# A change to a kernel

A Trainium2 kernel in raw Bass. Each change is traced through the code before it is run; then its result is given, and at the end why.

## The inputs

From the reference program:

~~~python
D_MODEL = 1024
BATCH = 1
SEQ = 256
DEPTH = 4
GRID_W = 64
CTX_LEN = 256
N_MIXERS = 3
EPS = 1e-6
NEG_INF = -1e30
ROPE_BASE = 10000.0
ADA_STD = 0.02
A_HEADS = 16
A_KV_HEADS = 4
A_HEAD_DIM = 64
A_WINDOW = 128
A_BLOCK = 128
A_WIDTH = A_HEADS * A_HEAD_DIM
A_KV_WIDTH = A_KV_HEADS * A_HEAD_DIM
A_IN = 2 * A_WIDTH + 2 * A_KV_WIDTH
B_HEADS = 8
B_NOPE = 128
B_ROPE = 64
B_VDIM = 128
B_Q_RANK = 256
B_KV_RANK = 128
B_BLOCK = 128
B_WIDTH = B_HEADS * B_VDIM
B_IN = B_Q_RANK + B_KV_RANK + B_ROPE + B_WIDTH
C_HEADS = 4
C_QK_DIM = 128
C_V_DIM = 256
C_QK_WIDTH = C_HEADS * C_QK_DIM
C_WIDTH = C_HEADS * C_V_DIM
C_CONV = 5
C_CHUNK = 128
C_IN = 2 * C_QK_WIDTH + 3 * C_WIDTH + 4 * C_HEADS
F_BIAS = 3.0
DEPTH_2 = 1
ATTN_HEADS = 8
ATTN_HD = 64
ATTN_WIDTH = ATTN_HEADS * ATTN_HD
DILATED_PATTERNS = ((128, 1), (512, 4), (2048, 16))
ATTN_BLOCK = 128
DN_HEADS = 4
DN_KD = 128
DN_VD = 128
DN_QK_WIDTH = DN_HEADS * DN_KD
DN_V_WIDTH = DN_HEADS * DN_VD
CONV_K = 4
DN_CHUNK = 64
def setup_inputs(seed=0):
    out = dict(first_inputs(seed))
    for name, value in second_inputs(seed + 1).items():
        if name != "x":
            out[name + "_2"] = value
    return out
def setup_inputs(seed=0):
    import zlib
    import numpy as np
    out = dict(_drawn_inputs(seed))
    spreads = {}
    factors = {'l0_sink': 8.0,
     'l1_g_qa': 3.266,
     'l3_sink': 8.0,
     'norm1_w_2': 4.444,
     'dt_bias_2': 4.01,
     'dn_norm_w_2': 7.798,
     'b_router_2': 64.0,
     'b1_2': 64.0,
     'b2_2': 64.0,
     'norm2_w_2': 8.0}
    for name, (base, spread) in spreads.items():
        noise = np.random.default_rng([zlib.crc32(name.encode()), seed]).standard_normal(out[name].shape)
        drawn = base * np.exp(spread * noise) if base else spread * noise
        out[name] = jnp.asarray(drawn.astype(out[name].dtype))
    for name, factor in factors.items():
        out[name] = (out[name] * factor).astype(out[name].dtype)
    return out
~~~

## The kernel

This version passes the check below. Parts that the changes do not touch are left out, as marked.

~~~python
from contextlib import ExitStack
import concourse.bass as bass
from concourse import mybir
F32 = mybir.dt.float32
I32 = mybir.dt.int32
U32 = mybir.dt.uint32
ALU = mybir.AluOpType
ACT = mybir.ActivationFunctionType
AX = mybir.AxisListType.X
P = 128
D = 1024
KT = D // P
LAT = 256
CTX = 256
TOK = LAT + CTX
TT = TOK // P
# ... lines 17 to 22 left out
        self.sem, self.base = sem, 0
    def at(self, n):
        return self.base + n
    def passed(self, n):
        self.base += n
class Chain:
    def __init__(self, sem):
        self.sem, self.n = sem, 0
# ... lines 31 to 33 left out
    def link(self, eng, ins):
        self.add(ins)
        eng.wait_ge(self.sem, self.n)
class WeightStream:
# ... lines 38 to 40 left out
    def add(self, name, w, cuts=None):
        self.first[name] = len(self.chunks)
        rows, cols = w.shape
# ... lines 44 to 101 left out
    at, n = {}, 0
    for k, v in tabs.items():
        at[k] = (n, n + v.shape[1])
        n += v.shape[1]
    return np.concatenate([np.asarray(v, np.float32) for v in tabs.values()], 1), at
# ... lines 107 to 115 left out
def layers_and_experts_kernel(nc, t, consts_at, out):
    ctx = ExitStack()
    with ctx:
        def sb(name, shape, dt=F32):
            return ctx.enter_context(nc.sbuf_tensor(name, shape, dt))
        def sem(name):
            return Signal(ctx.enter_context(nc.semaphore(name)))
        XT = sb("XT", [P, KT, TOK])
        HT = sb("HT", [P, KT, TOK])
        RING_N = SLOTS * KT * CH
        ARENA_N = 22656
        BIG = sb("BIG", [P, RING_N + ARENA_N])
        PW = sb("PW", [P, 4096])
        n_const = consts_at["partition"][1]
        CONST = sb("CONST", [P, n_const])
        COLS = sb("COLS", [P, 3, P])
# ... lines 132 to 145 left out
            def take(self, *shape):
                n = 1
                for s in shape:
                    n *= s
                v = BIG[:, RING_N + self.at:RING_N + self.at + n]
                self.at += n
                assert self.at <= ARENA_N, self.at
                names = "abcd"[:len(shape)]
                return v.rearrange(f"p ({' '.join(names)}) -> p {' '.join(names)}",
                                   **dict(zip(names, shape))) if len(shape) > 1 else v
        YT = BIG[:, RING_N:RING_N + KT * TOK].rearrange("p (k t) -> p k t", k=KT)
        SQ = BIG[:, RING_N + KT * TOK:RING_N + 2 * KT * TOK].rearrange("p (k t) -> p k t", k=KT)
        PS = ctx.enter_context(nc.psum_tensor("PS", [P, 8, 512], F32))
# ... lines 159 to 161 left out
        ident, ones = const("ident"), const("ones")
# ... lines 163 to 165 left out
        for r, rows in enumerate(VECTOR_ROWS):
            n = 0
            for name, k in rows:
                col_at[name] = (r, n, n + k)
                n += k
        def col(name):
            r, a, b = col_at[name]
            return COLS[:, r, a:b]
# ... lines 174 to 199 left out
        ws.add("w_in_2", t["w_in_2"][:, 1536:3072])
        for part in (slice(3584, 3592), slice(0, 1536), slice(3072, 3584)):
            ws.add("w_in_2_rest", t["w_in_2"][:, part])
        ws.add("w_out_2", t["w_out_2"])
        ws.first["end"] = len(ws.chunks)
        BESIDE = {0: [(0, 4), (0, 5)] + [(1, c) for c in range(6)], 1: [(2, c) for c in range(6)], 2: [(3, c) for c in range(6)] + [(4, c) for c in range(8, 12)],
                  3: [(4, c) for c in range(8)]}
# ... lines 207 to 213 stand in the diff
        S = {n: sem(n) for n in names}
        def at(name, n):
            return S[name].sem, S[name].at(n)
        def tile_signals(ends):
            said, n = [], 0
            for chunk in ends:
                n += chunk is None
                said.append(at("tile_ready", n) if chunk is None else (chunk_used.sem, chunk + 1))
            return said, n
        class Modulations:
            def __init__(self, job, rows, bank, sizes, early=0, places=None, before=0):
                self.job, self.rows, self.bank = job, rows, bank
# ... lines 226 to 236 left out
            def load(self, sp, j):
                l, c = self.job[j]
                if j >= 2:
                    sp.wait_ge(*at("early_summed", j - 1))
# ... lines 241 to 243 left out
            def sum_rows(self, dve, a, b):
                for x in range(a, b):
                    j, k = x // KT, x % KT
                    two = self.job[j][0] < 4
                    if k == 0:
                        dve.wait_ge(*at(f"early_loaded{j % 2}", 32 * (j // 2 + 1)))
                        if j >= 3:
                            dve.wait_ge(*at("early_reduced", j - 2))
                    for h in range(2) if two else [k % 2]:
# ... lines 253 to 259 left out
                        if k == KT - 1 and h == 1:
                            ins.then_inc(S["early_summed"].sem, 1)
# ... lines 262 to 264 left out
            def reduce(self, pe, j):
                pe.wait_ge(*at("early_summed", j + 1))
# ... lines 267 to 273 left out
                ins.then_inc(S["early_reduced"].sem, 1)
# ... lines 275 to 278 left out
            def multiply(self, pe, j):
                chunk, (b, m) = self.ring(j), self.place(j)
                ws.wait(pe, chunk)
                if m == 0 and b >= 1:
                    pe.wait_ge(*at("columns_taken", self.before + b))
# ... lines 284 to 291 left out
            def copy(self, act, b):
                if self.last(b) < self.early:
                    act.wait_ge(*at("early_reduced", self.early))
                else:
                    act.wait_ge(chunk_used.sem, self.ring(self.last(b)) + 1)
                nc.scalar.copy(self.rows, self.sums()).then_inc(S["rows_copied"].sem, 1)
# ... lines 298 to 305 left out
            def take(self, dve, b):
                dve.wait_ge(*at("columns_ready", self.before + b + 1))
                first, end = self.starts[b], self.starts[b + 1]
                turned = self.sums()[:, 0:12 * self.size(b)].rearrange("p (q h m s) -> p q m h s", q=2, h=2, m=self.size(b))
                j = first
                while j < end:
                    l, c = self.job[j]
                    n = 1
                    while j + n < end and self.job[j + n] == (l, c + n):
                        n += 1
                    s = slice(2, 3) if l == 4 else slice(0, 2)
                    bias = col("b_ada_2" if l == 4 else f"l{l}_b_ada")[:, 4 * c:4 * (c + n)].rearrange("p (m h q) -> p q m h", h=2, q=2)
                    dst = modulation(l)[:, 4 * c:4 * (c + n), :].rearrange("p (m h q) s -> p q m h s", h=2, q=2)
                    for q in range(2):
                        ins = nc.vector.tensor_tensor(dst[:, q], turned[:, q, j - first:j - first + n, :, s],
                                                      bias[:, q].unsqueeze(3).to_broadcast([P, n, 2, s.stop - s.start]), ALU.add)
                        if j + n < end or q == 0:
                            dve_chain.add(ins)
                    j += n
                ins.then_inc(S["columns_taken"].sem, 1)
# ... lines 326 to 339 left out
            def passed(self):
                for n in ("rows_copied", "columns_ready", "columns_taken"):
                    S[n].passed(self.batches)
                for n in ("early_summed", "early_reduced"):
                    S[n].passed(self.early)
                for n in ("early_loaded0", "early_loaded1"):
                    S[n].passed(16 * self.early)
# ... lines 347 to 351 left out
        LATENT, CONTEXT, ALL = slice(0, LAT), slice(LAT, TOK), slice(0, TOK)
        def square(act, k, tok, sq):
            nc.scalar.activation(sq[:, k, tok], XT[:, k, tok], ACT.Square).then_inc(S["squares_ready"].sem, 1)
        def sum_squares(pe, tok, sums, sq):
            for k in range(KT):
                pe.wait_ge(*at("squares_ready", k + 1))
                ins = nc.tensor.matmul(sums, ones, sq[:, k, tok], start=(k == 0), stop=(k == KT - 1))
            ins.then_inc(S["square_sum_ready"].sem, 1)
        def add_squares(pool, tok):
            for k in range(1, KT):
                pool.wait_ge(*at("squares_ready", k + 1))
# ... lines 363 to 365 left out
            ins.then_inc(S["squares_added"].sem, 1)
        def add_halves(dve, tok):
            dve.wait_ge(*at("squares_ready", KT))
            nc.vector.tensor_tensor(SQ[:, 0:4, tok], SQ[:, 0:4, tok], SQ[:, 4:KT, tok], ALU.add).then_inc(S["squares_added"].sem, 1)
        def sum_halves(pe, tok, sums):
            pe.wait_ge(*at("squares_added", 1))
            for k in range(4):
                ins = nc.tensor.matmul(sums, ones, SQ[:, k, tok], start=(k == 0), stop=(k == 3))
            ins.then_inc(S["square_sum_ready"].sem, 1)
        def sum_added(pe, tok, sums):
            pe.wait_ge(*at("squares_added", 1))
            nc.tensor.matmul(sums, ones, SQ[:, 0, tok], start=True, stop=True).then_inc(S["square_sum_ready"].sem, 1)
        def root(act, sums, tok, nth=0):
            act.wait_ge(*at("square_sum_ready", nth + 1))
            nc.scalar.activation(RMS[:, tok], sums, ACT.Sqrt, bias=const("eps"), scale=1.0 / D).then_inc(S["rms_ready"].sem, 1)
        def inverse(dve, tok, nth=0):
            dve.wait_ge(*at("rms_ready", nth + 1))
            dve_chain.link(dve, nc.vector.reciprocal(RSTD[:, tok], RMS[:, tok]))
        def residual(dve, tok):
            for k in range(KT):
                dve_chain.link(dve, nc.vector.tensor_tensor(YT[:, k, tok], YT[:, k, tok], RSTD[:, tok], ALU.mult))
                nc.vector.tensor_tensor(XT[:, k, tok], YT[:, k, tok], XT[:, k, tok], ALU.add).then_inc(S["residual_ready"].sem, 1)
        def norm_gain(dve, l, g_pre, streams, part=0, a=0, b=KT):
            m = modulation(l)[:, 3 * KT * part:, :]
            dve_chain.link(dve, nc.vector.scalar_tensor_tensor(GAIN[:, a:b, 0:streams], m[:, KT + a:KT + b, :], 1.0,
                                                               col(g_pre)[:, a:b].unsqueeze(2).to_broadcast([P, b - a, streams]),
                                                               ALU.add, ALU.mult))
        def norm_rows(dve, tok, rows=range(KT)):
            for k in rows:
                nc.vector.tensor_tensor(HT[:, k, tok], XT[:, k, tok], RSTD[:, tok], ALU.mult).then_inc(S["normed_ready"].sem, 1)
        def modulate_rows(act, l, s, tok, nth=0, part=0, rows=range(KT)):
            for k in rows:
# ... lines 398 to 400 left out
        def norm_vector(dve, l, g_pre, streams, part=0):
            norm_gain(dve, l, g_pre, streams, part)
            for tok in (LATENT, CONTEXT)[:streams]:
                norm_rows(dve, tok)
        def norm_scalar(act, l, streams, part=0):
            for s, tok in enumerate((LATENT, CONTEXT)[:streams]):
                modulate_rows(act, l, s, tok, nth=s, part=part)
        def context_vector(dve):
# ... lines 409 to 412 left out
            norm_rows(dve, CONTEXT)
        def context_scalar(act, l, evict=None):
            root(act, PS[:, 6, 0:LAT], CONTEXT)
            for k in range(KT):
                act.wait_ge(*at("residual_ready", k + 1))
                square(act, k, CONTEXT, SQ)
# ... lines 419 to 426 left out
        def first_tiles(pe, pending, tiles, product):
            if pending:
                nc.tensor.matmul(PS[:, 6, 0:LAT], ones, SQ[:, 0, CONTEXT], start=True, stop=True).then_inc(
                    S["square_sum_ready"].sem, 1)
            for s, tok in enumerate((LATENT, CONTEXT)):
# ... lines 432 to 442 left out
                            ins.then_inc(done[0], 1)
        def norm_passed(streams, pending=False):
            S["normed_ready"].passed(KT if pending else KT * streams)
            S["h_ready"].passed(KT if pending else KT * streams)
            if pending:
                S["residual_ready"].passed(KT)
                S["squares_ready"].passed(KT)
                S["squares_added"].passed(1)
# ... lines 451 to 467 stand in the diff
                sp.dma_start(BC[:], t["broadcast_row"].partition_broadcast(P)).then_inc(S["late_loaded"].sem, 16)
                sp.dma_start(CONST[:, early:], t["consts"][:, early:]).then_inc(S["late_loaded"].sem, 16)
            @block.gpsimd
            def _(pool):
                nc.gpsimd.memset(COND[:], 0.0).then_inc(S["a_ready"].sem, 1)
                pool_chain.link(pool, nc.gpsimd.memset(UNIT[:], 0.0))
# ... lines 474 to 499 stand in the diff
                    mods.multiply(pe, j)
                mods.turn(pe, 0)
            @block.scalar
# ... lines 503 to 536 stand in the diff
            tiles = [(s, m) for s in range(streams) for m in range(KT)]
            done, n_plain = tile_signals([first + m // 4 if s == streams - 1 and m % 4 == 3 else None for s, m in tiles])
            beside = streams == 2
            with nc.Block() as block:
                @block.sync
                def _(sp):
                    ws.load_until(sp, first + 2)
                @block.gpsimd
# ... lines 545 to 548 left out
                def _(pe):
                    def sum_tiles():
                        pe.wait_ge(*at("c_ready", 1))
                        nc.tensor.matmul(PS[:, 4, 0:LAT], ones, SQ[:, 0, LATENT], start=True, stop=True).then_inc(
                            S["square_sum_ready"].sem, 1)
                    for j, (s, m) in enumerate(tiles):
# ... lines 555 to 567 left out
                    if not beside:
                        sum_tiles()
                        sum_squares(pe, LATENT, PS[:, 5, 0:LAT], SQ)
                @block.scalar
                def _(act):
                    def squares():
                        for k in range(KT):
                            act.wait_ge(*at("residual_ready", k + 1))
                            square(act, k, LATENT, SQ)
                    act.wait_ge(*at("b_ready", 1))
                    for j, (s, m) in enumerate(tiles):
                        act.wait_ge(*done[j])
                        tok = slice(s * LAT, (s + 1) * LAT)
                        nc.scalar.activation(SQ[:, m, tok], PS[:, j % 4, 0:LAT], ACT.Square).then_inc(S["a_ready"].sem, 1)
# ... lines 582 to 585 left out
                        if (s, m) == (1, 2):
                            squares()
                        if (s, m) == (1, 4):
                            root(act, PS[:, 5, 0:LAT], LATENT, 1)
                        if (s, m) in ((1, 5), (1, 6)):
                            modulate_rows(act, l + 1, 0, LATENT, rows=range(4 * (m - 5), 4 * (m - 4)))
                    if not beside:
                        root(act, PS[:, 4, 0:LAT], LATENT)
                        squares()
                        root(act, PS[:, 5, 0:LAT], LATENT, 1)
                @block.vector
                def _(dve):
                    def sum_tiles(s):
# ... lines 599 to 604 left out
                        ins.then_inc(S["c_ready"].sem, 1)
# ... lines 606 to 632 left out
        def project_out_by_tokens(l, ot):
            first = ws.first[f"l{l}_w_out"]
            done, n_plain = tile_signals([first + m // 4 if m % 4 == 3 else None for m in range(KT)])
            with nc.Block() as block:
# ... lines 637 to 640 left out
                def _(pool):
                    for k in range(1, KT):
                        pool.wait_ge(*at("squares_ready", k + 1))
# ... lines 644 to 646 left out
                    ins.then_inc(S["squares_added"].sem, 1)
                @block.tensor
                def _(pe):
# ... lines 650 to 665 left out
                    pe.wait_ge(*at("squares_added", 1))
                    sum_by_tokens(3, HT[:, 0, CONTEXT])
                    pe.wait_ge(*at("c_ready", 1))
# ... lines 669 to 672 left out
                    sum_by_tokens(1, YT[:, 0, CONTEXT], YT[:, KT - 1, CONTEXT]).then_inc(S["square_sum_ready"].sem, 1)
                @block.scalar
                def _(act):
                    for k in range(KT):
                        nc.scalar.activation(HT[:, k, CONTEXT], XT[:, k, LATENT], ACT.Square).then_inc(S["squares_ready"].sem, 1)
                    act.wait_ge(*at("b_ready", 1))
                    for m in range(KT):
# ... lines 680 to 682 left out
                        nc.scalar.activation(SQ[:, m, CONTEXT], out_m, ACT.Square, scale=gate_m).then_inc(S["a_ready"].sem, 1)
# ... lines 684 to 686 left out
                def _(dve):
# ... lines 688 to 690 left out
                    for m in range(KT):
# ... lines 692 to 697 left out
                        nc.vector.tensor_tensor(YT[:, m, CONTEXT], YT[:, m, LATENT], XT[:, m, LATENT], ALU.mult).then_inc(S["d_ready"].sem, 1)
                        if 0 < m < KT - 1:
                            dve.wait_ge(*at("d_ready", m + 1))
                            ins = nc.vector.tensor_tensor(YT[:, 0, CONTEXT], YT[:, 0, CONTEXT], YT[:, m, CONTEXT], ALU.add)
                            if m == KT - 2:
                                ins.then_inc(S["c_ready"].sem, 1)
# ... lines 704 to 719 left out
        def attention(units, scale, score, value, mask_of, sink, gate, together=True, mods=None, parts=1):
# ... lines 721 to 734 left out
            with nc.Block() as block:
# ... lines 736 to 788 left out
                def _(act):
# ... lines 790 to 802 left out
                    def copies(i):
# ... lines 804 to 806 left out
                        for h in range(2):
                            act.wait_ge(*at("probs_turned", 2 * i + h + 1))
                            nc.scalar.copy(turned[:, i % 2, h, 0:n], PS[:, 4 + h, 0:n]).then_inc(S["turned_copied"].sem, 1)
# ... lines 810 to 880 left out
        def window_layer(i, need_ctx):
# ... lines 882 to 888 left out
            rows = a.take(256)
# ... lines 890 to 906 left out
            with nc.Block() as block:
# ... lines 908 to 929 left out
                def _(pe):
# ... lines 931 to 948 left out
                    else:
                        pe.wait_ge(*at("first_loaded", 16))
# ... lines 951 to 959 left out
                        pe.wait_ge(*at("late_loaded", 32))
                    for j, (kind, m, c, x, tok) in enumerate(tiles):
# ... lines 962 to 979 left out
                        if j in reduced_behind:
                            for x in range(2):
                                mods.reduce(pe, 2 * reduced_behind.index(j) + x)
                @block.scalar
                def _(act):
                    def rows_scalar(act, rows):
                        for k in rows:
                            for s, tok in enumerate((LATENT, CONTEXT)):
                                modulate_rows(act, i, s, tok, rows=[k])
                    def evict(j):
                        kind, m, c, x, tok = tiles[j]
                        act.wait_ge(*done[j])
                        if kind == "z" and m == 0 and not pending:
                            act.wait_ge(*at("early_summed", 2))
# ... lines 994 to 998 left out
                    else:
                        rows_scalar(act, range(4))
                        mods_high.copy(act, 0)
                        rows_scalar(act, range(4, KT))
                    for j in range(4 if pending else 0, len(tiles)):
                        evict(j)
                        if j == reduced_behind[-1]:
                            mods.copy(act, 0)
                @block.vector
                def _(dve):
# ... lines 1009 to 1016 stand in the diff
                        norm_rows(dve, ALL, range(4, KT))
                        dve.wait_ge(*at("late_loaded", 32))
                    x = sums_beside[0]
                    mods.sum_rows(dve, 0, x)
                    for n, j in enumerate(roped):
                        kind, m, _, _, _ = tiles[j]
                        dve.wait_ge(*at("tile_taken", j + 1))
                        rope_turn(dve, (qt if kind == "q" else kt_)[:, m, :], n, tmp)
# ... lines 1025 to 1035 left out
            else:
                S["normed_ready"].passed(KT)
                S["h_ready"].passed(2 * KT)
                S["late_loaded"].passed(32)
                S["first_loaded"].passed(16)
# ... lines 1041 to 1067 left out
        def latent_layer():
            heads, nope, rot, rank_q, rank_kv = 8, 128, 64, 256, 128
            a = Arena()
            qn, qr, kn = a.take(heads, TOK), a.take(heads // 2, TOK), a.take(heads, TOK)
            kpe, v, zt = a.take(TOK), a.take(TT, heads * P), a.take(8, TOK)
            lowrank, sq, tmp = a.take(3, TOK), a.take(3, TOK), a.take(LAT)
# ... lines 1074 to 1087 left out
            with nc.Block() as block:
# ... lines 1089 to 1172 left out
                def _(act):
                    context_scalar(act, 1)
                    for j, (kind, m, c) in enumerate(tiles):
# ... lines 1176 to 1180 left out
                            nc.scalar.activation(sq[:, m, :], o, ACT.Square).then_inc(S["a_ready"].sem, 1)
                        if kind == "z" and m == 4:
# ... lines 1183 to 1185 left out
                            act.wait_ge(*at("early_summed", 2))
                        if (kind, m) in (("kn", 0), ("v", 0)):
                            act.wait_ge(*at("early_summed", 5 if kind == "kn" else 6))
                        if kind == "z" and m == 6:
                            act.wait_ge(*at("rstd_ready", 2))
                        if (kind, m) == ("qn", 0):
                            act.wait_ge(*at("early_summed", 4))
# ... lines 1193 to 1255 left out
        def memory_layer():
            H, DV = 4, 256
# ... lines 1258 to 1273 left out
            def take(*shape):
                n = 1
                for x in shape:
                    n *= x
                v = SM[:, small[0]:small[0] + n]
                small[0] += n
                names = "abcd"[:len(shape)]
                return v if len(shape) == 1 else v.rearrange(f"p ({' '.join(names)}) -> p {' '.join(names)}",
                                                             **dict(zip(names, shape)))
# ... lines 1283 to 1299 left out
            with nc.Block() as block:
# ... lines 1301 to 1322 left out
                    nc.gpsimd.memset(raw[:, :, :, LAT + 2:LAT + 4], 0.0).then_inc(S["a_ready"].sem, 1)
                    nc.gpsimd.memset(va[:, :, :, DV:DV + 1], 1.0)
                @block.tensor
                def _(pe):
# ... lines 1327 to 1354 left out
                    pe.wait_ge(*at("columns_taken", 1))
                    pe.wait_ge(*at("c_ready", 4))
# ... lines 1357 to 1367 left out
                def _(act):
                    context_scalar(act, 2)
                    for j, (kind, m, c) in enumerate(tiles):
                        act.wait_ge(*done[j])
                        o = PS[:, j if j < 6 else j % 4, :]
                        if kind == "g":
                            nc.scalar.copy(quarters, o).then_inc(S["e_ready"].sem, 1)
# ... lines 1375 to 1388 left out
                    for n in range(TT):
                        act.wait_ge(*at("transposed", n + 1))
                        nc.scalar.copy(ktok[:, n, :, :], PS[:, 4 + n, :].rearrange("p (h d) -> p h d", h=H)).then_inc(
                            S["d_ready"].sem, 1)
                @block.vector
                def _(dve):
# ... lines 1395 to 1410 left out
                    for m in range(4, 8):
                        dve.wait_ge(*at("scaled_ready", m + 1))
                        nc.vector.tensor_scalar(qk[:, m, :], qk[:, m, :], P ** -0.5, None, ALU.mult).then_inc(S["c_ready"].sem, 1)
# ... lines 1414 to 1437 left out
            with nc.Block() as block:
# ... lines 1439 to 1442 left out
                def _(pe):
# ... lines 1444 to 1449 left out
                    nc.tensor.matmul(PS[:, 0, 32:64], ones, f, start=True, stop=True).then_inc(S["c_ready"].sem, 1)
# ... lines 1451 to 1466 left out
                def _(act):
                    act.wait_ge(*at("a_ready", 1))
                    act_chain.add(nc.scalar.activation(flat(ex), flat(t1), ACT.Exp, scale=-1.0))
                    act.wait_ge(act_chain.sem, act_chain.n)
# ... lines 1471 to 1484 left out
                def _(dve):
                    ig, fg = gates[:, :, :, 0, :], gates[:, :, :, 1, :]
                    tt, ts = nc.vector.tensor_tensor, nc.vector.tensor_scalar
                    nc.vector.scalar_tensor_tensor(t1, fg, -1.0, fg, ALU.mult, ALU.max).then_inc(S["a_ready"].sem, 1)
# ... lines 1489 to 1491 left out
                    dve.wait_ge(*at("c_ready", 1))
# ... lines 1493 to 1557 left out
            with nc.Block() as block:
# ... lines 1559 to 1562 left out
                def _(pe):
# ... lines 1564 to 1578 left out
                    for i, (j, d, h) in enumerate(units):
# ... lines 1580 to 1582 left out
                        if j < 3:
                            s = upto(i, "state")
                            pe.wait_ge(*at("b_ready", s + 1))
                            if s >= 1:
                                pe.wait_ge(*at("c_ready", s))
# ... lines 1588 to 1603 left out
                        nc.tensor.transpose(PS[:, 6, 0:P], sq[:, i % 2, :], ident).then_inc(S["probs_turned"].sem, 1)
# ... lines 1605 to 1608 left out
                def _(act):
# ... lines 1610 to 1617 left out
                    for i, (j, d, h) in enumerate(units):
# ... lines 1619 to 1621 left out
                        if j < 3:
# ... lines 1623 to 1626 left out
                            nc.scalar.activation(added, PS[:, 2, 0:DV + 1], ACT.Copy, scale=flat(gain)[:, c:c + 1]).then_inc(
                                S["c_ready"].sem, 1)
# ... lines 1629 to 1690 left out
                                                       accum_out=flat(rs)[:, c:c + 1]).then_inc(S["a_ready"].sem, 1)
# ... lines 1692 to 1725 left out
            squares = PW[:].rearrange("p (n h v) -> p n h v", n=TT, h=H)
# ... lines 1727 to 1736 left out
                        nc.vector.tensor_tensor(x, x, og[:, n, :], ALU.mult).then_inc(S["a_ready"].sem, 1)
# ... lines 1738 to 1762 left out
                        square_piece(3, h, squares[:, 3, h, :]).then_inc(S["squares_ready"].sem, 1)
# ... lines 1764 to 1769 left out
                            nc.scalar.activation(gated(n, h), gated(n, h), ACT.Copy, scale=rr[:, c:c + 1]).then_inc(S["c_ready"].sem, 1)
# ... lines 1771 to 1805 left out
        def hybrid_mixer():
            H = 4
# ... lines 1808 to 1816 left out
            def take(*shape):
                n = 1
                for x in shape:
                    n *= x
                v = SM[:, small[0]:small[0] + n]
                small[0] += n
                names = "abcd"[:len(shape)]
                return v if len(shape) == 1 else v.rearrange(f"p ({' '.join(names)}) -> p {' '.join(names)}",
                                                             **dict(zip(names, shape)))
# ... lines 1826 to 1855 left out
                    nc.gpsimd.memset(raw[:, :, 0:3], 0.0).then_inc(S["a_ready"].sem, 1)
# ... lines 1857 to 1893 left out
                                S["square_sum_ready"].sem, 1)
# ... lines 1895 to 1913 left out
                        S["rms_ready"].sem, 1)
                    act.wait_ge(*at("f_ready", 1))
                    nc.scalar.activation(token_root[:, 2:4], token_square, ACT.Sqrt, bias=const("eps"), scale=1.0 / D).then_inc(
                        S["rms_ready"].sem, 1)
# ... lines 1918 to 1934 left out
                                nc.scalar.activation(sq8[:, k, :], qkv[:, k, :], ACT.Square).then_inc(S["squares_ready"].sem, 1)
# ... lines 1936 to 2004 left out
                    nc.vector.scalar_tensor_tensor(t1, x1, -1.0, x1, ALU.mult, ALU.max).then_inc(S["c_ready"].sem, 1)
# ... lines 2006 to 2030 left out
                    nc.tensor.matmul(PS[:, 0, 8:16], ones, flat(g), start=True, stop=True).then_inc(S["a_ready"].sem, 1)
# ... lines 2032 to 2040 left out
                    ins.then_inc(S["c_ready"].sem, 1)
# ... lines 2042 to 2124 left out
                                                ALU.mult).then_inc(S["a_ready"].sem, 1)
# ... lines 2126 to 2169 left out
                            nc.scalar.copy(y[:, 4 * n:4 * n + 4, :], bank4(n)).then_inc(S["c_ready"].sem, 1)
# ... lines 2171 to 2194 left out
            with nc.Block() as block:
# ... lines 2196 to 2199 left out
                    ins.then_inc(S["a_ready"].sem, 1)
# ... lines 2201 to 2228 left out
                def _(act):
                    nc.scalar.activation(rr[:, 0:1], ones[:, 0:1], ACT.Sqrt)
                    act.wait_ge(*at("a_ready", 1))
                    nc.scalar.copy(s_, bank4(0)).then_inc(S["c_ready"].sem, 1)
# ... lines 2233 to 2235 left out
                    for n in range(2):
                        if n == 1:
                            act.wait_ge(*at("j_ready", 1))
                        for p in range(4 * n, 4 * n + 4 - n):
                            nc.scalar.activation(y[:, p, :], o_[:, p, :], ACT.Square, accum_out=rs[:, p:p + 1]).then_inc(
                                S["squares_ready"].sem, 1)
# ... lines 2242 to 2244 left out
                def _(dve):
# ... lines 2246 to 2250 left out
                    def invert(n, squared):
                        half = rs[:, 4 * n:4 * n + 4]
                        dve.wait_ge(*at("squares_ready", squared))
# ... lines 2254 to 2288 left out
        def routed_experts():
# ... lines 2290 to 2292 left out
            bias_landed = ctx.enter_context(nc.semaphore("expert_bias_landed"))
            rest = [12 * 2048 + KT * E]
            def take(buf, at, *shape):
                n = 1
                for x in shape:
                    n *= x
                v = buf[:, at[0]:at[0] + n]
                at[0] += n
                names = "abcd"[:len(shape)]
                return v if len(shape) == 1 else v.rearrange(f"p ({' '.join(names)}) -> p {' '.join(names)}",
                                                             **dict(zip(names, shape)))
# ... lines 2304 to 2314 left out
            norm_rows = take(BIG, rest, D)
# ... lines 2316 to 2341 left out
            used = ctx.enter_context(nc.semaphore("expert_chunk_used"))
            steps = ctx.enter_context(nc.semaphore("block_steps"))
            loop = {n: ctx.enter_context(nc.semaphore(n)) for n in (
# ... lines 2345 to 2349 left out
            out_rows, squares = htok, take(PW, [0], 4, 512)
            square_sums, sums, rms, rstd = take(SM, sm, 4), take(SM, sm, 2), take(SM, sm, 2), take(SM, sm, 2)
            ending = {n: ctx.enter_context(nc.semaphore(n)) for n in (
# ... lines 2353 to 2355 left out
            with nc.Block() as block:
# ... lines 2357 to 2360 left out
                def _(sp):
                    ws.load_until(sp, first + 2)
                    sp.dma_start(w_router, t["w_router_2"].rearrange("(k p) e -> p k e", p=P)).then_inc(S["tokens_loaded"].sem, 16)
# ... lines 2364 to 2370 left out
                    sp.dma_start(bias2[0:E, :], t["b2_2"]).then_inc(S["late_loaded"].sem, 16)
                    sp.dma_start(norm_rows, t["final_norm_w_2"].partition_broadcast(P)).then_inc(S["late_loaded"].sem, 16)
# ... lines 2373 to 2396 left out
                def _(act):
# ... lines 2398 to 2400 left out
                    act.wait_ge(*at("square_sum_ready", 1))
                    nc.scalar.activation(token_rms, PS[:, 4:6, 0], ACT.Sqrt, bias=const("eps"), scale=1.0 / D).then_inc(S["rms_ready"].sem, 1)
                    modulate_rows(act, 4, 0, LATENT, part=1, rows=range(6))
                    act.wait_ge(*at("scores_ready", 1))
                    nc.scalar.copy(scores_by[0:E, :], PS[0:E, 7, 0:LAT]).then_inc(S["e_ready"].sem, 1)
                    for n in range(4):
                        act.wait_ge(*at("transposed", n + 1))
                        nc.scalar.copy(htok[:, n // 2, n % 2 * 512:n % 2 * 512 + 512], PS[:, token_bank[n], :]).then_inc(
                            S["d_ready"].sem, 1)
                    def copy_gains(g):
                        act.wait_ge(*at("transposed", 6 - g))
                        nc.scalar.copy(gain_split[64 * g:64 * g + 64, :], PS[64 * g:64 * g + 64, 7, :])
                        nc.scalar.copy(gain_rows[:, g * 512:g * 512 + 512], PS[:, 7, :]).then_inc(loop["gains_copied"], 1)
                    def copy_gathered(i):
                        act.wait_ge(loop["gathered"], i + 1)
                        nc.scalar.copy(xg, PS[:, 6, :]).then_inc(loop["gathered_copied"], 1)
                    def copy_turned(i):
                        act.wait_ge(loop["gather_turned"], i + 1)
                        nc.scalar.copy(xt, PS[:, 6, :].rearrange("p (j g s) -> p j g s", j=4, g=2)).then_inc(loop["xt_copied"], 1)
# ... lines 2420 to 2425 left out
                    def one_block(i):
# ... lines 2427 to 2430 left out
                        nc.scalar.copy(at_, PS[:, 7, :].rearrange("p (j g s) -> p j g s", j=4, g=2)).then_inc(loop["act_copied"], 1)
                        copy_turned(i + 1)
                    act.wait_ge(loop["gates_turned"], 1)
                    nc.scalar.copy(gates_by[0:E + 2 * K, :], PS[0:E + 2 * K, 7, 0:LAT]).then_inc(loop["gates_copied"], 1)
# ... lines 2435 to 2437 left out
                    def square_half(bank):
                        nc.scalar.activation(squares[:, bank, :], PS[:, bank, :], ACT.Square, accum_out=square_sums[:, bank:bank + 1]).then_inc(
                            ending["half_summed"], 1)
                    def root_of_tile(n):
                        act.wait_ge(ending["tile_summed"], n + 1)
                        nc.scalar.activation(rms[:, n:n + 1], sums[:, n:n + 1], ACT.Sqrt, bias=const("eps"), scale=1.0 / D).then_inc(
# ... lines 2444 to 2461 left out
                def _(pe):
# ... lines 2463 to 2471 left out
                    for k in range(KT):
                        pe.wait_ge(*at("squares_ready", k + 1))
# ... lines 2474 to 2476 left out
                    ins.then_inc(S["square_sum_ready"].sem, 1)
# ... lines 2478 to 2483 left out
                    pe.wait_ge(*at("tokens_loaded", 16))
# ... lines 2485 to 2495 left out
                    ins.then_inc(S["c_ready"].sem, 1)
# ... lines 2497 to 2506 left out
                    nc.tensor.matmul(PS[:, 6, E:2 * E], const("before"), sel[:, 0, :], start=True, stop=True)
                    nc.tensor.matmul(PS[:, 6, 2 * E:3 * E], const("before"), sel[:, 1, :], start=True, stop=False)
                    nc.tensor.matmul(PS[:, 6, 2 * E:3 * E], ones, sel[:, 0, :], start=False, stop=True).then_inc(S["b_ready"].sem, 1)
# ... lines 2510 to 2585 left out
                    def sort_and_plan(c):
                        if c == 0:
                            pe.wait_ge(loop["ranked"], 1)
                            pe.wait_ge(loop["gains_copied"], 1)
                            nc.tensor.matmul(PS[:, 7, 2 * P:2 * P + 2 * E], ones[0:E, :], flat(later[0:E, :, :]), start=True, stop=True).then_inc(
                                loop["order_ready"], 1)
                        if c == 1:
                            pe.wait_ge(loop["plan_ready"], 1)
                            nc.tensor.transpose(PS[0:5, 7, 0:P], plan_by, ident).then_inc(loop["plan_turned"], 1)
# ... lines 2595 to 2641 left out
                def _(dve):
                    norm_gain(dve, 4, "norm2_w_2", 1, part=1)
                    for m in range(KT):
                        dve.wait_ge(*done[m])
                        nc.vector.scalar_tensor_tensor(XT[:, m, 0:LAT], PS[:, m, 0:LAT], modulation(4)[:, 2 * KT + m, :],
                                                       XT[:, m, 0:LAT], ALU.mult, ALU.add).then_inc(S["residual_ready"].sem, 1)
                    dve.wait_ge(*at("rms_ready", 1))
                    nc.vector.reciprocal(token_rstd, token_rms).then_inc(S["inverse_ready"].sem, 1)
                    def link(ins):
                        dve_chain.link(dve, ins)
# ... lines 2652 to 2657 left out
                    for k in range(KT):
                        if k == 0:
                            dve.wait_ge(*at("rstd_ready", 1))
                        if k < 6:
                            tt(HT[:, k, LATENT], XT[:, k, LATENT], PS[:, 6, 0:LAT], ALU.mult).then_inc(S["normed_ready"].sem, 1)
# ... lines 2663 to 2666 left out
                    dve.wait_ge(*at("c_ready", 1))
# ... lines 2668 to 2793 left out
                    dve.wait_ge(*at("late_loaded", 32))
# ... lines 2795 to 2805 left out
                    def weigh(bank):
                        nc.vector.tensor_tensor(out_rows[:, bank // 2, bank % 2 * 512:bank % 2 * 512 + 512], PS[:, bank, :],
                                                norm_rows[:, bank % 2 * 512:bank % 2 * 512 + 512], ALU.mult).then_inc(ending["half_weighed"], 1)
# ... lines 2809 to 2837 left out
            S["squares_ready"].passed(KT)
            for n in ("square_sum_ready", "rms_ready", "inverse_ready"):
# ... lines 2840 to 2842 left out
            for n, k in (("transposed", 6), ("d_ready", 4), ("scores_ready", 1), ("a_ready", 1), ("b_ready", 1), ("c_ready", 1), ("e_ready", 1),
                         ("tokens_loaded", 16)):
                S[n].passed(k)
            S["rstd_ready"].passed(1)
            S["late_loaded"].passed(32)
        routed_experts()
_OUTS = [((1, 256, 1024), "float32")]
def kernel(**inputs):
    import numpy as _np
    import concourse.bacc as _bacc
    from concourse import mybir as _mybir
    from concourse.bass_utils import run_bass_kernel_spmd as _run
    nc = _bacc.Bacc("TRN2", target_bir_lowering=False, num_devices=1)
    arrays, aps = {}, {}
    def give(name, a):
        arrays[f"in_{name}"] = a
        aps[name] = nc.dram_tensor(f"in_{name}", a.shape, _mybir.dt.from_np(a.dtype), kind="ExternalInput").ap()
# ... lines 2860 to 2871 stand in the diff
        give(name, a)
    table, at = constant_tables()
    give("consts", table)
    shape, dtype = _OUTS[0]
    out = nc.dram_tensor("out_0", shape, _mybir.dt.from_np(_np.dtype(dtype)), kind="ExternalOutput").ap()
    layers_and_experts_kernel(nc, aps, at, out)
    r = _run(nc, [arrays], core_ids=[0])
    return r.results[0]["out_0"]
~~~

## The check

Each version is built for the chip and then run in the instruction-level simulator with its race detector on. The run must end, and the outputs must be finite and agree with the reference within bounds. A version can fail by a data race, a semaphore race, a deadlock, NaN or inf, wrong values, a read of memory that it has not written, or a refusal by the build. The simulator fills memory that was never written with NaN and refuses most reads of bytes that still belong to an earlier tile.

## Change 1, to the kernel above

~~~diff
--- before.py
+++ after.py
@@ -207,7 +207,7 @@
         dve_chain = Chain(ctx.enter_context(nc.semaphore("dve_chain")))
         act_chain = Chain(ctx.enter_context(nc.semaphore("act_chain")))
         pool_chain = Chain(ctx.enter_context(nc.semaphore("pool_chain")))
-        names = ("vectors_loaded first_loaded early_loaded0 early_loaded1 early_summed early_reduced tokens_loaded consts_loaded late_loaded transposed transposed_taken cond_ready squares_ready squares_added "
+        names = ("vectors_loaded first_loaded early_loaded0 early_loaded1 early_summed early_reduced tokens_loaded late_tokens_loaded consts_loaded late_loaded transposed transposed_taken cond_ready squares_ready squares_added "
                  "square_sum_ready rms_ready inverse_ready rstd_ready scaled_ready tile_ready tile_taken rope_mixed rope_taken "
                  "scores_ready max_ready exp_ready scores_used probs_ready probs_turned turned_copied heads_ready "
                  "heads_taken rows_copied columns_ready columns_taken h_ready normed_ready residual_ready a_ready b_ready c_ready d_ready e_ready f_ready g_ready i_ready j_ready k_ready").split()
@@ -451,17 +451,18 @@
                 S["square_sum_ready"].passed(2)
                 S["rms_ready"].passed(2)
         arena = Arena()
-        tok0, _, vec_rows = arena.take(TT, D), arena.take(KT * TOK), arena.take(3, P)
+        arena.take(2 * KT * TOK)
         early = consts_at["eps"][1]
         mods = Modulations([(0, 0), (0, 2)], arena.take(256), 7, [2])
+        by_act, by_dve, in_order = [0, 1, 4, 5], [2, 3, 6, 7], [0, 2, 1, 3, 4, 6, 5, 7]
         w_first = BIG[:, RING_N + ARENA_N - KT * CH:].rearrange("p (k n) -> p k n", k=KT)
         with nc.Block() as block:
             @block.sync
             def _(sp):
+                sp.dma_start(XT[:, 0:4, :], t["token_columns"][:, 0:4, :]).then_inc(S["tokens_loaded"].sem, 16)
                 sp.dma_start(CONST[:, 0:early], t["consts"][:, 0:early]).then_inc(S["consts_loaded"].sem, 16)
-                sp.dma_start(tok0[:, 0:2, :], t["x"].rearrange("o (a p) d -> p (o a) d", p=P)).then_inc(S["tokens_loaded"].sem, 16)
-                sp.dma_start(tok0[:, 2:4, :], t["ctx"].rearrange("o (a p) d -> p (o a) d", p=P)).then_inc(S["tokens_loaded"].sem, 16)
-                sp.dma_start(vec_rows, t["vector_rows"].rearrange("r p n -> p r n")).then_inc(S["vectors_loaded"].sem, 16)
+                sp.dma_start(COLS[:], t["vector_columns"]).then_inc(S["vectors_loaded"].sem, 16)
+                sp.dma_start(XT[:, 4:KT, :], t["token_columns"][:, 4:KT, :]).then_inc(S["late_tokens_loaded"].sem, 16)
                 ws.load_until(sp, 2 - SLOTS)
                 sp.dma_start(w_first, t["l0_w_in"][:, 0:CH].rearrange("(k p) n -> p k n", p=P)).then_inc(S["first_loaded"].sem, 16)
                 ws.load_until(sp, 1)
@@ -474,26 +475,13 @@
                 pool_chain.add(nc.gpsimd.memset(UNIT[:, 31:32], 1.0))
             @block.tensor
             def _(pe):
-                def sum_row(k):
-                    pe.wait_ge(*at("squares_ready", k + 1))
-                    return nc.tensor.matmul(PS[:, 6, :], ones, SQ[:, k, :], start=(k == 0), stop=(k == KT - 1))
                 pe.wait_ge(*at("consts_loaded", 16))
-                pe.wait_ge(*at("tokens_loaded", 32))
-                for k in range(KT):
-                    if k >= 6:
-                        pe.wait_ge(*at("transposed_taken", k - 5))
-                    for a in range(TT):
-                        ins = nc.tensor.transpose(PS[:, k % 6, a * P:(a + 1) * P], tok0[:, a, k * P:(k + 1) * P], ident)
-                    ins.then_inc(S["transposed"].sem, 1)
-                    if k == 1:
-                        pe.wait_ge(*at("vectors_loaded", 16))
-                        for r in range(3):
-                            ins = nc.tensor.transpose(PS[:, 7, r * P:(r + 1) * P], vec_rows[:, r, :], ident)
-                        ins.then_inc(S["c_ready"].sem, 1)
-                    if k >= 3:
-                        sum_row(k - 3)
-                for k in range(KT - 3, KT):
-                    ins = sum_row(k)
+                for n, k in enumerate(in_order):
+                    if k in by_act:
+                        pe.wait_ge(*at("squares_ready", by_act.index(k) + 1))
+                    else:
+                        pe.wait_ge(*at("squares_added", by_dve.index(k) + 1))
+                    ins = nc.tensor.matmul(PS[:, 6, :], ones, SQ[:, k, :], start=(n == 0), stop=(n == KT - 1))
                 ins.then_inc(S["square_sum_ready"].sem, 1)
                 pe.wait_ge(*at("cond_ready", 1))
                 for j in range(len(mods.job)):
@@ -503,34 +491,35 @@
             def _(act):
                 def squares(rows):
                     for k in rows:
-                        act.wait_ge(*at("transposed_taken", k + 1))
+                        act.wait_ge(*at("tokens_loaded" if k < 4 else "late_tokens_loaded", 16))
                         square(act, k, ALL, SQ)
-                squares(range(2))
-                act.wait_ge(*at("c_ready", 1))
-                act_chain.link(act, nc.scalar.copy(COLS[:], PS[:, 7, 0:3 * P].rearrange("p (r n) -> p r n", r=3)))
-                squares(range(2, KT))
+                squares(by_act[0:2])
+                act.wait_ge(*at("vectors_loaded", 16))
                 act.wait_ge(*at("a_ready", 1))
                 for n, name in enumerate(("c", "c_ctx", "c_2")):
                     ins = nc.scalar.activation(COND[:, :, 27 + n], col(name), ACT.Silu)
                 ins.then_inc(S["cond_ready"].sem, 1)
+                squares(by_act[2:4])
                 root(act, PS[:, 6, :], ALL)
                 mods.copy(act, 0)
             @block.vector
             def _(dve):
-                for k in range(KT):
-                    dve.wait_ge(*at("transposed", k + 1))
-                    nc.vector.tensor_copy(XT[:, k, :], PS[:, k % 6, :]).then_inc(S["transposed_taken"].sem, 1)
+                for k in by_dve:
+                    dve.wait_ge(*at("tokens_loaded" if k < 4 else "late_tokens_loaded", 16))
+                    nc.vector.tensor_tensor(SQ[:, k, :], XT[:, k, :], XT[:, k, :], ALU.mult).then_inc(S["squares_added"].sem, 1)
                 inverse(dve, ALL)
-                dve.wait_ge(*at("cond_ready", 1))
+                norm_rows(dve, ALL, range(4))
+                dve.wait_ge(*at("vectors_loaded", 16))
                 mods.take(dve, 0)
+                dve.wait_ge(*at("columns_taken", 1))
+                norm_gain(dve, 0, "l0_g_pre", 2, a=0, b=4)
         S["consts_loaded"].passed(16)
-        S["tokens_loaded"].passed(32)
-        S["vectors_loaded"].passed(16)
-        S["transposed"].passed(KT)
-        S["transposed_taken"].passed(KT)
-        for n in ("cond_ready", "a_ready", "c_ready", "square_sum_ready", "rms_ready"):
+        for n in ("tokens_loaded", "late_tokens_loaded", "vectors_loaded"):
+            S[n].passed(16)
+        for n in ("cond_ready", "a_ready", "square_sum_ready", "rms_ready"):
             S[n].passed(1)
-        S["squares_ready"].passed(KT)
+        S["squares_ready"].passed(4)
+        S["squares_added"].passed(4)
         mods.passed()
         def project_out(l, ot, streams):
             first = ws.first[f"l{l}_w_out"]
@@ -1009,8 +998,6 @@
                     if pending:
                         context_vector(dve)
                     else:
-                        norm_gain(dve, i, f"l{i}_g_pre", 2, a=0, b=4)
-                        norm_rows(dve, ALL, range(4))
                         mods_high.take(dve, 0)
                         dve.wait_ge(*at("columns_taken", 1))
                         norm_gain(dve, i, f"l{i}_g_pre", 2, a=4, b=KT)
@@ -2860,12 +2847,15 @@
     inputs = {name: _np.ascontiguousarray(a) for name, a in inputs.items()}
     packed = {name for r in VECTOR_ROWS for name, _ in r} | {name for name, _ in BROADCAST}
     rows = [_np.concatenate([inputs[name].reshape(k, P) for name, k in r]) for r in VECTOR_ROWS]
-    give("vector_rows", _np.stack([_np.concatenate([r, _np.zeros((P - len(r), P), r.dtype)]) for r in rows]))
+    rows = _np.stack([_np.concatenate([r, _np.zeros((P - len(r), P), r.dtype)]) for r in rows])
+    give("vector_columns", _np.ascontiguousarray(rows.transpose(2, 0, 1)))
+    tokens = _np.concatenate([inputs["x"][0], inputs["ctx"][0]])
+    give("token_columns", _np.ascontiguousarray(tokens.T.reshape(KT, P, TOK).transpose(1, 0, 2)))
     give("broadcast_row", _np.concatenate([inputs[name].reshape(-1) for name, _ in BROADCAST]))
     gate_up = inputs["b1_2"].reshape(32, 2, 2, 512).transpose(0, 2, 1, 3).reshape(32, 2, 1024)
     give("b1_rows", _np.repeat(gate_up, 2, axis=1).reshape(32, 16, 256))
     for name, a in inputs.items():
-        if name in packed or name == "b1_2":
+        if name in packed or name in ("b1_2", "x", "ctx"):
             continue
         if name.endswith("_2") and a.ndim > 1:
             a = a.reshape(a.shape[1:])
~~~

### Trace

1. The diff, hunk by hunk.
 - Names: adds the semaphore `late_tokens_loaded`.
 - Arena: `tok0` and `vec_rows` go; `arena.take(2 * KT * TOK)` reserves 8192 floats, the span of YT and SQ. `mods` rows then come at 8192.
 - SP: `token_columns` rows 0:4 and 4:8 go straight to XT, and `vector_columns` straight to COLS.
 - PE: transposes into banks 0..5 and 7 go; eight sums into bank 6 follow `in_order`.
 - ACT: squares rows 0, 1, 4, 5; the COLS copy goes; Silu now waits on `vectors_loaded`.
 - DVE: squares rows 2, 3, 6, 7 on `squares_added`; adds `norm_rows(0..3)`, `mods.take`, then `norm_gain` a=0, b=4.
 - Passed calls: new counts. Window layer: the DVE loses `norm_gain` and `norm_rows` of rows 0..3.
 - Host: new arrays, with `x` and `ctx` no longer given.

2. Arena size. Before: tok0 TT*D = 4096, KT*TOK = 4096, vec_rows 384, so the rows began at 8576. Now 2*8*512 = 8192, then 256 to 8448. YT covers 0..4096 and SQ 4096..8192 of the arena, so the mods rows clear SQ. `w_first` occupies the last KT*CH of the arena; its position is unchanged. The end of the reserved part shrinks, so no new overlap arises there.

3. Host layout. `tokens` is [512, 1024]; `tokens.T` is [1024, 512]; reshape to (8, 128, 512) and transpose(1, 0, 2) gives [p, k, t] = tokens[t, 128k+p]. The old path transposed tok0[:, a, k*P:(k+1)*P] into columns a*P of XT row k, with a = 0, 1 for x and 2, 3 for ctx. The same values result. `rows` [3, 128, 128] is [r, n, p]; transpose(2, 0, 1) gives [p, r, n], which matches COLS [P, 3, P]. Both are float32 like XT and COLS if the inputs are.

4. Does a later part read `t["x"]`, `t["ctx"]` or `t["vector_rows"]`? The printed lines use them only in the removed loads; no printed remaining line names them. Some parts are left out, but tokens live in XT after this block. `x_2` does not exist, since the input setup skips x in the second group.

5. DMA waits. `tokens_loaded`: one DMA, 16, waited at 16. `late_tokens_loaded`: one DMA, 16. `vectors_loaded`: one DMA, 16. Each semaphore has one transfer in flight, so a full 16 means all data landed, as the DMA page of the Trainium skill states. `passed(16)` for each agrees. The expert block later waits `at("tokens_loaded", 16)` with base 16, hence 32: the router load adds 16. Consistent. Before, the base was 32.

6. PE order. n=0: k=0, by_act.index 0, squares_ready 1. n=1: k=2, squares_added 1. n=2: k=1, squares_ready 2. n=3: k=3, squares_added 2. n=4: k=4, squares_ready 3. n=5: k=6, squares_added 3. n=6: k=5, squares_ready 4. n=7: k=7, squares_added 4. All eight rows are summed once, start on the first and stop on the last, in bank 6, a full 512 columns. `ones` comes from consts within `early`, waited at 16. `square_sum_ready` gets one increment.

7. ACT. `squares([0,1])` waits on tokens and writes SQ rows 0, 1. Then vectors and a_ready (the COND memset) before Silu. `squares([4,5])` next. `root` waits on square_sum_ready 1, reads bank 6 and `const("eps")`. Does ACT hold a wait for consts? `square_sum_ready` follows PE's consts wait and its matmuls, so eps, in `early = consts_at["eps"][1]`, is ordered transitively. Does deadlock arise? PE needs ACT squares 4, which need late tokens only; `cond_ready` is waited by PE after the sums. `a_ready` comes from Pool's first instruction. No cycle.

8. DVE. Squares use XT twice, both from partition 0, so legal. `inverse` waits rms_ready 1 and links RSTD through dve_chain. `norm_rows(dve, ALL, range(4))` reads XT and RSTD and writes HT, incrementing normed_ready 4 times. Is XT ordered for rows 0, 1? DVE waited on tokens_loaded at k=2. HT is not otherwise touched in this block by a printed line.

9. `mods.take` waits columns_ready, then reads `col(...)` from COLS after vectors_loaded. Its q=0 instruction does `dve_chain.add`, which increments without waiting; the last increments columns_taken. Then the wait for columns_taken 1, with base 0 here, and `norm_gain`. Does that cover the q=0 write? The wait observes only the last instruction's completion, but `mods.take` for two jobs (0,0),(0,2) has several runs: c=0 and c=2 are not adjacent, so n=1 each; instructions q0, q1 (j=0), q0, q1 (last). m[KT + a : KT + b] is rows 8..12, i.e. chunk c=2, written by both q=0 and q=1 of the last run. VectorE is strict FIFO by the Trainium skill's tensor-engine page, and columns_taken on the later instruction completes after the earlier. Is the same idiom used in the window layer: `mods_high.take`, `columns_taken` wait, `norm_gain`? It is, with the same structure. The count 1 there is after passed, base moved by one batch. In addition norm_gain's chain link waits dve_chain up to its own count, but after issue; the q=0 chain increments are counted before columns_taken on the same engine in order.

10. normed_ready across blocks. Four increments occur in the first block and are not passed there. The window layer's `norm_rows(ALL, range(4, KT))` makes four more, total 8, and `S["normed_ready"].passed(KT)` follows. `modulate_rows` has its waits left out, but with base 0 and rows 0..3 they would meet values 1..4 already posted. Rows 4..7 meet 5..8. The totals agree.

11. Does the window layer's removed `norm_gain` carry an order ACT needed? ACT's modulate reads GAIN rows 0..3; formerly norm_gain linked before norm_rows, so normed_ready implied GAIN. Now normed_ready 1..4 precede GAIN in program order, but the gain is finished in the first block: `dve_chain.link` makes DVE wait for its completion before leaving the block. The window layer's `with nc.Block()` stands between, and other cross-block reads (modulations) rest on the block's end. Shift columns m rows 0..3, written by take, stand before as well.

12. ACT's chain link and the removed `c_ready` of block one: passed list drops c_ready, transposed, transposed_taken; none is incremented now. squares_ready 4 and squares_added 4 are passed. Bank 7 is now first used by mods; formerly COLS's copy preceded it. Mods' rows lie in the arena after SQ; PE's reads come after rows_copied. Does bank 7 need a prior clear? The matmul start is in left-out lines, unaltered.

13. Forecast: the riskiest access is ACT's read of GAIN rows 0..3 in the window layer without an ordering by normed_ready; `dve_chain.link` in norm_gain plus the block boundary closes it. Counts and layouts agree, so a pass is expected.

Verdict before the run: it passes the check (chance of passing: 81 in 100).

### Result

The version passed the check. It also gave the right result on a Trainium2 chip.

## Why change 1 passed

A near version failed with a semaphore race:

~~~text
SemaphoreRace: DVE (I-149) waits for semaphore $113 tokens_loaded >= 16, which can be met by SP (I-52) (incremented it to 16) and also by SP (I-55) (incremented it to 32): on hardware the wait may pass after either.
~~~

From that version to this one (the hunks that bear on the fault; one other is left out):

~~~diff
--- before.py
+++ after.py
@@ -208,5 +208,5 @@
         act_chain = Chain(ctx.enter_context(nc.semaphore("act_chain")))
         pool_chain = Chain(ctx.enter_context(nc.semaphore("pool_chain")))
-        names = ("vectors_loaded first_loaded early_loaded0 early_loaded1 early_summed early_reduced tokens_loaded consts_loaded late_loaded transposed transposed_taken cond_ready squares_ready squares_added "
+        names = ("vectors_loaded first_loaded early_loaded0 early_loaded1 early_summed early_reduced tokens_loaded late_tokens_loaded consts_loaded late_loaded transposed transposed_taken cond_ready squares_ready squares_added "
                  "square_sum_ready rms_ready inverse_ready rstd_ready scaled_ready tile_ready tile_taken rope_mixed rope_taken "
                  "scores_ready max_ready exp_ready scores_used probs_ready probs_turned turned_copied heads_ready "
@@ -463,5 +463,5 @@
                 sp.dma_start(CONST[:, 0:early], t["consts"][:, 0:early]).then_inc(S["consts_loaded"].sem, 16)
                 sp.dma_start(COLS[:], t["vector_columns"]).then_inc(S["vectors_loaded"].sem, 16)
-                sp.dma_start(XT[:, 4:KT, :], t["token_columns"][:, 4:KT, :]).then_inc(S["tokens_loaded"].sem, 16)
+                sp.dma_start(XT[:, 4:KT, :], t["token_columns"][:, 4:KT, :]).then_inc(S["late_tokens_loaded"].sem, 16)
                 ws.load_until(sp, 2 - SLOTS)
                 sp.dma_start(w_first, t["l0_w_in"][:, 0:CH].rearrange("(k p) n -> p k n", p=P)).then_inc(S["first_loaded"].sem, 16)
@@ -492,5 +492,5 @@
                 def squares(rows):
                     for k in rows:
-                        act.wait_ge(*at("tokens_loaded", 16 * (k // 4 + 1)))
+                        act.wait_ge(*at("tokens_loaded" if k < 4 else "late_tokens_loaded", 16))
                         square(act, k, ALL, SQ)
                 squares(by_act[0:2])
@@ -506,5 +506,5 @@
             def _(dve):
                 for k in by_dve:
-                    dve.wait_ge(*at("tokens_loaded", 16 * (k // 4 + 1)))
+                    dve.wait_ge(*at("tokens_loaded" if k < 4 else "late_tokens_loaded", 16))
                     nc.vector.tensor_tensor(SQ[:, k, :], XT[:, k, :], XT[:, k, :], ALU.mult).then_inc(S["squares_added"].sem, 1)
                 inverse(dve, ALL)
@@ -512,7 +512,9 @@
                 dve.wait_ge(*at("vectors_loaded", 16))
                 mods.take(dve, 0)
+                dve.wait_ge(*at("columns_taken", 1))
+                norm_gain(dve, 0, "l0_g_pre", 2, a=0, b=4)
         S["consts_loaded"].passed(16)
-        S["tokens_loaded"].passed(32)
-        S["vectors_loaded"].passed(16)
+        for n in ("tokens_loaded", "late_tokens_loaded", "vectors_loaded"):
+            S[n].passed(16)
         for n in ("cond_ready", "a_ready", "square_sum_ready", "rms_ready"):
             S[n].passed(1)
~~~

The place where the near version broke was the token load, now two DMAs into `XT` with consumers that start after the first. The near version counted both on one semaphore: `tokens_loaded >= 16` could be met by SP (I-52), raising it to 16, or by SP (I-55), raising it to 32. Its waits were `16 * (k // 4 + 1)`, so rows below 4 waited for 16 while the second load could be in flight.

The message states the checker's rule: a wait that different increments can meet is a race, here because the second load's increment is ordered neither after the wait nor after the first load's increment. The Trainium skill's DMA page gives the chip's reason: each transfer's 16 is posted by engines that finish independently, so two transfers in flight on one semaphore can make up a 16 before the first has landed.

This version gives rows 4 to 7 their own name, `.then_inc(S["late_tokens_loaded"].sem, 16)`, and both consumers choose `"tokens_loaded" if k < 4 else "late_tokens_loaded"`, each waiting for 16 from one DMA. The old code also put two loads on `tokens_loaded`, but its printed PE wait was for 32, the sum of both.

The same diff also adds a `columns_taken` wait and `norm_gain` for rows 0 to 3 to the first block; the message does not concern them.

The trace in hindsight. Step 5 decided it: "Each semaphore has one transfer in flight", with 16 waited and 16 passed for each name. Step 6's order of eight sums and step 10's four plus four `normed_ready` increments recount correctly.

Step 1 is false where it lists `mods.take` among the DVE's additions: that line is unchanged in the diff. Step 7 is false in "which need late tokens only": in ACT's program order the squares of rows 4 and 5 also stand behind the waits on `vectors_loaded` and `a_ready`. Neither of those depends on PE, so its finding of no cycle stands.

Step 9 holds, but the likeness to the window layer closes nothing by itself. What closes it is the wait on `columns_taken` 1, incremented by the last `ins` of `take`, together with VectorE's order for the q=0 write before it.

Step 11 leans on the block's end, whose code is not printed, and step 10 on the left-out waits of `modulate_rows`; step 12 rests on left-out matmul lines. The pass settles these doubts for the simulator, and the chip's right result agrees.

To carry over. When one load is split into two DMAs so that consumers can start after the first, check that no consumer waits for a partial count on a semaphore both DMAs increment while the second DMA is ordered neither after that wait nor after the first DMA's increment; in that case each needs its own, or the wait must be for the full sum.
